# A change to a kernel

A Trainium2 kernel in raw Bass. Each change is traced through the code before it is run; then its result is given, and at the end why.

## The inputs

From the reference program:

~~~python
D_MODEL = 1024
BATCH = 1
SEQ = 512
DEPTH = 1
DEC_BATCH = 8
DEC_SEQ = 1
PAST_LEN = 4096
PAGE_SIZE = 128
N_META = 16
MIX_WIDTH = D_MODEL
SSM_WIDTH = MIX_WIDTH // 2
CONV_WIDTH = MIX_WIDTH - SSM_WIDTH
SSM_GROUP_CH = 16
SSM_GROUPS = SSM_WIDTH // SSM_GROUP_CH
SSM_STATE = 64
CONV_HEADS = 8
CONV_HEAD_DIM = CONV_WIDTH // CONV_HEADS
CONV_K = 3
N_EXPERTS = 32
TOP_K = 4
D_FF = D_MODEL
SWIGLU_LIMIT = 7.0
SWIGLU_ALPHA = 1.702
MOE_BLOCK = 128
EPS = 1e-5
DT_MIN = 1e-3
DT_MAX = 1e-1
kernel_name = "hymba_s5_shortconv_moe_step"
~~~

The reference program's inputs, by name, type and shape:

~~~text
x_prompt: float32 [1, 512, 1024]
x_sample: float32 [8, 1, 1024]
state_ssm_re: float32 [1, 8, 32, 64]
state_ssm_im: float32 [1, 8, 32, 64]
state_conv: float32 [1, 8, 2, 512]
meta_tokens: float32 [16, 1024]
norm_mix: float32 [1, 1024]
w_in: float32 [1, 1024, 2048]
ssm_a_re: float32 [1, 32, 64]
ssm_a_im: float32 [1, 32, 64]
ssm_log_dt: float32 [1, 32]
ssm_b_re: float32 [1, 32, 64, 16]
ssm_b_im: float32 [1, 32, 64, 16]
ssm_c_re: float32 [1, 32, 16, 64]
ssm_c_im: float32 [1, 32, 16, 64]
ssm_d: float32 [1, 512]
w_glu: float32 [1, 512, 512]
b_glu: float32 [1, 512]
conv_w: float32 [1, 3, 512]
norm_out_ssm: float32 [1, 512]
norm_out_conv: float32 [1, 512]
w_out: float32 [1, 1024, 1024]
norm_ffn: float32 [1, 1024]
w_router: float32 [1, 1024, 32]
b_router: float32 [1, 32]
w_gate_up: float32 [1, 32, 1024, 2048]
b_gate_up: float32 [1, 32, 2048]
w_down: float32 [1, 32, 1024, 1024]
b_down: float32 [1, 32, 1024]
norm_final: float32 [1024]
~~~

## The kernel

This version passes the check below. Parts that the changes do not touch are left out, as marked.

~~~python
import math
from contextlib import ExitStack
import concourse.bass as bass
from concourse import mybir
F32 = mybir.dt.float32
F32R = mybir.dt.float32r
BF16 = mybir.dt.bfloat16
I32 = mybir.dt.int32
U32 = mybir.dt.uint32
ALU = mybir.AluOpType
ACT = mybir.ActivationFunctionType
AX_X = mybir.AxisListType.X
P = 128
D = 1024
KD = D // P
NMETA, SEQ, NDEC = 16, 512, 8
NPROMPT = NMETA + SEQ
TOK = NPROMPT + NDEC
NT = (TOK + P - 1) // P
LAST = TOK - (NT - 1) * P
W = 512
MT = W // P
# ... lines 23 to 29 left out
E = 32
TOPK = 4
FF = D
# ... lines 33 to 35 left out
GROUP = 4
NOVER = ((TOK * TOPK + E * (P - 1)) // P - E + GROUP) // GROUP * GROUP
UNITS = 24
LOADS = 8
SLOTS = 6
MISS = 4096.0
HALF = 264
REST = TOK - HALF
def rows(i):
    return P if i < NT - 1 else LAST
# ... lines 46 to 49 left out
    done(nc.vector.tensor_scalar(t, t, -0.5, 1.5, ALU.mult, ALU.add))
    return nc.vector.tensor_tensor(r, r, t, ALU.mult)
def hybrid_step(nc, a, out):
# ... lines 53 to 59 stand in the diff
            return stack.enter_context(nc.sbuf_tensor(name, shape, dt))
        def sem(name):
            return ctx.enter_context(nc.semaphore(name))
        bank = [ctx.enter_context(nc.psum_tensor(f"bank{i}", [P, 512], F32)) for i in range(8)]
        keep = {
            "x": sb(ctx, "x", [P, NT, D]),
            "ident": sb(ctx, "ident", [P, P]),
            "ones": sb(ctx, "ones_col", [P, 1]),
            "conv_ss": sb(ctx, "conv_ss", [P, NT]),
                "ring_lo": sb(ctx, "ring_lo", [P, 16, 1024]),
        }
        with ExitStack() as st:
            mid = {
                "ymix": sb(st, "ymix", [P, MT, TOK]),
                "cmix": sb(st, "cmix", [P, MT, TOK]),
                "w_out": sb(st, "w_out", [P, KD, D]),
            }
            with ExitStack() as s1:
                mixer(nc, a, out, scratch, s1, sb, sem, bank, keep, mid)
            with ExitStack() as s2:
                tables = loop_tables(s2, sb)
                with ExitStack() as s3:
                    router(nc, a, scratch, s3, sb, sem, bank, keep, mid, tables)
                landed = keep["landed"]
                experts(nc, a, scratch, s2, sb, sem, bank, keep, mid, tables, landed)
        with ExitStack() as s4:
            combine(nc, a, out, scratch, s4, sb, sem, keep)
def mixer(nc, a, out, scratch, stack, sb, sem, bank, keep, mid):
    def buf(name, shape, dt=F32):
        return sb(stack, name, shape, dt)
    x, ident = keep["x"], keep["ident"]
    pcol = buf("pcol", [P, 36])
    flat = keep["ring_lo"][:, :, :].rearrange("p a b -> p (a b)")
# ... lines 93 to 110 left out
    hT = buf("hT", [P, KD, TOK])
    hflat = hT[:, :, :].rearrange("p k t -> p (k t)")
    csq = hflat[:, MT * TOK:2 * MT * TOK]
# ... lines 114 to 117 left out
    zg = buf("zg", [P, MT, TOK + 2])
# ... lines 119 to 121 left out
    xs = [xs0[:, 0:D], ublk_flat[:, 0:D]]
    junk = ublk_flat[:, D:2 * D]
# ... lines 124 to 135 left out
    tmp = buf("tmp", [P, 2 * TOK])
# ... lines 137 to 141 left out
    cbl = ublk_flat[0:2 * NDEC, 2 * D:2 * D + W]
    cbt = buf("cbt", [P, MT, 2 * NDEC])
    crow = ct[:, :, :, :].rearrange("p r g h -> p (r g h)")[0:2 + NDEC, :]
    ones = keep["ones"][:, :]
# ... lines 146 to 148 left out
    names = ("ident cleared prow_in prow_psum pcol a_in dt_exp arow a_psum par exps b_in c_in c_psum ct "
             "s0_psum s0_done cb_in cb_psum cbt ss var root rstd xs xT_psum hT proj u_stored u_blk_in apow "
             "p_ready q_ready pt_psum wb k_psum k_sb toep v_psum v "
             "state_in y_psum y_blk yt_psum y_ch st_ready st_psum sttr crow_psum crow "
             "csq gel_in gel_sig y_gelu glu_psum glu_sig out_done cz").split()
    s = {n: sem("m_" + n) for n in names}
    x_in = [sem(f"m_x_in{i}") for i in range(NT)]
    w_in_in = [sem(f"m_w_in{i}") for i in range(4)]
    wglu_in = sem("m_wglu")
    proj_free = [sem("m_proj_free0"), sem("m_proj_free1")]
    dve_step, pool_step = sem("m_dve_step"), sem("m_pool_step")
    keep["wout_in"] = [sem("wout_in0"), sem("wout_in1")]
    keep["x_again"] = sem("x_again")
# ... lines 162 to 165 left out
    block = stack.enter_context(nc.Block())
    @block.sync
    def _(sp):
# ... lines 169 to 185 left out
        sp.dma_start(scratch["u"].rearrange("(m p) t c -> p m (t c)", p=P),
# ... lines 187 to 189 left out
        u_src = scratch["u"].rearrange("(g h) t c -> t h g c", h=GCH)
# ... lines 191 to 200 left out
        for r, (p_out, s_out) in enumerate((("re_p", "re_s"), ("im_p", "im_s"))):
# ... lines 202 to 208 left out
        for b in range(2):
# ... lines 210 to 213 left out
            sp.dma_start(mid["w_out"][:, b * MT:(b + 1) * MT], w_out_src[b]).then_inc(keep["wout_in"][b], 16)
        for i in range(NT - 1):
            load_x(i, keep["x_again"])
        sp.wait_ge(s["out_done"], 7 * 16)
    @block.scalar
    def _(act):
# ... lines 220 to 226 left out
        for i in range(NT):
            n = rows(i)
            act.wait_ge(x_in[i], 32 if i in (0, NT - 1) else 16)
            nc.scalar.activation(junk[0:n], x[0:n, i, :], ACT.Square, accum_out=ss[0:n, i:i + 1]).then_inc(s["ss"], 1)
            act.wait_ge(s["var"], i + 1)
            nc.scalar.activation(ss[0:n, NT + i:NT + i + 1], ss[0:n, i:i + 1], ACT.Sqrt).then_inc(s["root"], 1)
# ... lines 233 to 240 left out
        nc.scalar.activation(sm[:, 1, :], par[:, 2, :], ACT.Exp, scale=float(CH)).then_inc(s["exps"], 1)
        act.wait_ge(s["cleared"], 1)
        for n, m in enumerate(ORDER):
# ... lines 244 to 252 left out
            else:
                dst = zg[:, m - 4, 2:2 + TOK]
                nc.scalar.activation(dst[:, 0:HALF], b0[:, 0:HALF], ACT.Copy)
                nc.scalar.activation(dst[:, HALF:TOK], b1[:, 0:REST], ACT.Copy).then_inc(proj_free[n % 2], 1)
# ... lines 257 to 268 left out
        nc.scalar.activation(csq, mid["cmix"][:, :, :].rearrange("p m t -> p (m t)"), ACT.Square).then_inc(s["csq"], 1)
# ... lines 270 to 288 left out
        act.wait_ge(keep["wout_in"][0], 16)
# ... lines 290 to 297 left out
    def _(pool):
        nc.gpsimd.memset(ident[:], 0.0).then_inc(pool_step, 1)
        pool.wait_ge(pool_step, 1)
        nc.gpsimd.affine_select(out=ident[:], in_=ident[:], compare_op=ALU.not_equal, fill=1.0, base=0,
                                pattern=[[-1, P]], channel_multiplier=1).then_inc(s["ident"], 1)
        for r, n in enumerate(("ssm_b_re", "ssm_b_im")):
            for g2 in range(2):
                pool.dma_start(bt[g2 * NS:(g2 + 1) * NS, r], a[n][0].rearrange("(g a) n h -> a n g h", a=2)[g2]).then_inc(s["b_in"], 16)
        for r, n in enumerate(("ssm_c_re", "ssm_c_im")):
# ... lines 307 to 310 left out
        for r, n in enumerate(("state_ssm_re", "state_ssm_im")):
# ... lines 312 to 323 left out
        steps = pool_step
        n = 1
        for t in range(CH):
            ar = apow[:, 0, t + 1, :].unsqueeze(2).to_broadcast([P, GP, GCH])
            ai = apow[:, 1, t + 1, :].unsqueeze(2).to_broadcast([P, GP, GCH])
# ... lines 329 to 343 left out
    def _(pe):
# ... lines 345 to 347 left out
        def x_transposes(i):
            n = rows(i)
            pe.wait_ge(s["xs"], i + 1)
            if i >= 2:
                pe.wait_ge(s["hT"], 2 * (i - 1))
            for k in range(KD):
                last = nc.tensor.transpose(bank[4 + 2 * (i % 2) + k // 4][:, (k % 4) * P:(k % 4) * P + n],
                                           xs[i % 2][0:n, k * P:(k + 1) * P], ident[0:n, 0:n])
            last.then_inc(s["xT_psum"], 1)
        for i in range(NT):
            x_transposes(i)
# ... lines 359 to 392 left out
        for n, m in enumerate(ORDER):
# ... lines 394 to 396 left out
            for k in range(KD):
                wk = w_in[:, m // 4, k, (m % 4) * P:(m % 4 + 1) * P]
                nc.tensor.matmul(bank[2 * (n % 2)][:, 0:HALF], wk, hT[:, k, 0:HALF], start=(k == 0), stop=(k == KD - 1))
                last = nc.tensor.matmul(bank[2 * (n % 2) + 1][:, 0:REST], wk, hT[:, k, HALF:TOK], start=(k == 0), stop=(k == KD - 1))
# ... lines 401 to 471 left out
        for i in range(NT):
            nc.tensor.matmul(bank[6][0:rows(i), 3 * P + i:3 * P + i + 1], csq[:, i * P:i * P + rows(i)], ones[:, 0:1], start=True, stop=True)
# ... lines 474 to 497 left out
    def _(dve):
        count = [0]
        def done(ins):
            count[0] += 1
            ins.then_inc(dve_step, 1)
            dve.wait_ge(dve_step, count[0])
# ... lines 504 to 520 left out
        nc.vector.memset(ones, 1.0)
        dve.wait_ge(s["pcol"], 1)
        def take_hT(i):
            n = rows(i)
            dve.wait_ge(s["xT_psum"], i + 1)
            for q in range(2):
                tt(hT[:, 4 * q:4 * q + 4, i * P:i * P + n],
                   bank[4 + 2 * (i % 2) + q][:].rearrange("p (k t) -> p k t", k=4)[:, :, 0:n],
                   pcol[:, NM + 4 * q:NM + 4 * q + 4].unsqueeze(2).to_broadcast([P, 4, n]), ALU.mult).then_inc(s["hT"], 1)
        for i in range(NT):
            n = rows(i)
            dve.wait_ge(s["ss"], i + 1)
            ts(ss[0:n, i:i + 1], ss[0:n, i:i + 1], 1.0 / D, ALU.mult, EPS, ALU.add).then_inc(s["var"], 1)
            dve.wait_ge(s["root"], i + 1)
# ... lines 535 to 539 left out
        for j in range(2):
            last = tt(arow[:, 2 + j, :].rearrange("g (a n) -> g a n", a=2), arow[:, j, :].rearrange("g (a n) -> g a n", a=2),
                      dtrow[:].unsqueeze(2).to_broadcast([GP, 2, NS]), ALU.mult)
# ... lines 543 to 550 left out
        c2 = float(math.floor((2 * math.pi - c1) * 2 ** 20) / 2 ** 20)
# ... lines 552 to 587 left out
        for h in (1, 2, 4):
            hi = [apow[:, c, h, :].unsqueeze(1).to_broadcast([P, h, GP]) for c in range(2)]
# ... lines 590 to 597 left out
        while have < NCH:
            n = min(have, NCH - have)
            hi = [rot[:, c, :, have - 1:have].to_broadcast([P, GP, n]) for c in range(2)]
# ... lines 601 to 620 left out
        cmul(bbar[:, 0], bbar[:, 1], cr.unsqueeze(2).to_broadcast([P, GP, GCH]), ci.unsqueeze(2).to_broadcast([P, GP, GCH]),
# ... lines 622 to 639 left out
        done(nc.vector.tensor_copy(rho_v, rho.unsqueeze(2).to_broadcast([P, GP, NCH])))
        nc.vector.memset(rho_v[:, :, 0:1], 0.0).then_inc(s["s0_done"], 1)
        for i in range(CH):
            ar = apow[:, 0, CH - 1 - i, :].unsqueeze(2).to_broadcast([P, GP, GCH])
            ai = apow[:, 1, CH - 1 - i, :].unsqueeze(2).to_broadcast([P, GP, GCH])
# ... lines 645 to 647 left out
        for m in range(MT):
# ... lines 649 to 652 left out
            tt(zg[:, m, 2 + HALF:2 + TOK], zg[:, m, 2 + HALF:2 + TOK], bank[2 * (n % 2) + 1][:, 0:REST], ALU.mult).then_inc(proj_free[n % 2], 1)
# ... lines 654 to 656 left out
            acc, accd = conv[:, 0:NPROMPT], conv[:, NPROMPT:TOK]
            old = cbt[:, m, :].rearrange("p (b k) -> p k b", k=2)
            ts(acc, zg[:, m, 0:NPROMPT], w[0], ALU.mult)
            done(ts(accd, old[:, 0], w[0], ALU.mult))
            stt(acc, zg[:, m, 1:1 + NPROMPT], w[1], acc, ALU.mult, ALU.add)
            done(stt(accd, old[:, 1], w[1], accd, ALU.mult, ALU.add))
            done(stt(conv, zg[:, m, 2:2 + TOK], w[2], conv, ALU.mult, ALU.add))
        def conv_gate_out(m):
# ... lines 665 to 667 left out
            tt(mid["cmix"][:, m, HALF:TOK], mid["cmix"][:, m, HALF:TOK], bank[2 * (n % 2) + 1][:, 0:REST], ALU.mult).then_inc(proj_free[n % 2], 1)
# ... lines 669 to 692 left out
        ab = [apow[:, c, 1, :].unsqueeze(2).to_broadcast([P, GP, NDEC]) for c in range(2)]
# ... lines 694 to 700 left out
        done(tt(csq[:, 0:2 * TOK], csq[:, 0:2 * TOK], csq[:, 2 * TOK:4 * TOK], ALU.add))
        tt(csq[:, 0:TOK], csq[:, 0:TOK], csq[:, TOK:2 * TOK], ALU.add).then_inc(s["csq"], 1)
# ... lines 703 to 708 left out
        nc.vector.tensor_copy(keep["conv_ss"][:, 0:NT - 1], bank[6][:, 3 * P:3 * P + NT - 1])
        nc.vector.tensor_copy(keep["conv_ss"][0:LAST, NT - 1:NT], bank[6][0:LAST, 3 * P + NT - 1:3 * P + NT])
# ... lines 711 to 723 left out
        for m in range(MT):
            dve.wait_ge(s["glu_sig"], 2 * (m + 1))
            tt(mid["ymix"][:, m, 0:NPROMPT].rearrange("p (c t) -> p t c", t=CH), yv[:, m, :, 0:NCH], gel_v(gel)[:, m, :, 0:NCH], ALU.mult)
            tt(mid["ymix"][:, m, NPROMPT:TOK], yv[:, m, 0, DEC0:YC], gel_v(gel)[:, m, 0, DEC0:YC], ALU.mult)
# ... lines 728 to 739 stand in the diff
        src = a["w_gate_up"][0].rearrange("e (p k) n -> e p k n", p=P)[e, :, 2 * j:2 * j + 2, :]
        dst = keep["ring_lo"][:, 4 * j:4 * j + 4, :].rearrange("p (k u) n -> p k (u n)", k=2)
    else:
# ... lines 743 to 746 left out
def router(nc, a, scratch, stack, sb, sem, bank, keep, mid, tb):
    def buf(name, shape, dt=F32):
        return sb(stack, name, shape, dt)
    x, ident = keep["x"], keep["ident"]
    ymix, cmix, w_out = mid["ymix"], mid["cmix"], mid["w_out"]
    sq = buf("sq", [P, MT, TOK])
    gffn = buf("gffn", [P, D])
    hf = buf("hf", [P, 2, D])
# ... lines 755 to 757 left out
    ones = buf("ones", [P, P])
# ... lines 759 to 762 left out
    jk = buf("jk", [P, D], BF16)
    lg = buf("lg", [P, NT, E])
    top = buf("top", [P, NT, 8])
    topi = buf("topi", [P, NT, 8], U32)
    topf = buf("topf", [P, NT, 8])
    iota_i = buf("iota_i", [P, P], I32)
    eqk = buf("eqk", [P, NT, E, TOPK])
    mask = buf("mask", [P, NT, E])
    mask_b = buf("mask_b", [P, NT, E], BF16)
    gate = buf("gate", [P, NT, E])
    gsum = buf("gsum", [P, NT])
    cum = buf("cum", [P, NT, E])
    tokv = buf("tokv", [P, NT])
# ... lines 776 to 783 stand in the diff
    bsrc = (a["b_gate_up"][0], a["b_down"][0])
    bias_src = []
    for h in range(NB):
        lo, hi, split = h * HB, (h + 1) * HB, 2 * FF
        pieces = [(bsrc[0][:, lo:min(hi, split)], 0)] if lo < split else []
        if hi > split:
            pieces.append((bsrc[1][:, max(lo - split, 0):hi - split], max(split - lo, 0)))
        bias_src.append(pieces)
# ... lines 792 to 798 stand in the diff
    TILES = [NT - 1] + list(range(NT - 1))
    block = stack.enter_context(nc.Block())
    @block.sync
    def _(sp):
        sp.dma_start(w_r[:], a["w_router"][0].rearrange("(p k) e -> p k e", p=P)).then_inc(s["wr_in"], 16)
        sp.dma_start(b_r[:], a["b_router"]).then_inc(s["wr_in"], 16)
        sp.dma_start(gffn[:], a["norm_ffn"].to_broadcast([P, D])).then_inc(s["gffn_in"], 16)
        for j in range(4):
            weight_load(sp, a, keep, mid, 0, j).then_inc(keep["landed"][j], 16)
        for q, i in enumerate(TILES):
            if q == NT - 1:
                sp.wait_ge(s["mm"], 2 * NT)
                for j in (4, 5):
# ... lines 812 to 821 stand in the diff
        steps = [0]
        def done(ins):
            steps[0] += 1
            ins.then_inc(s["pool_step"], 1)
            pool.wait_ge(s["pool_step"], steps[0])
        g.iota(iota_i[:], pattern=[[1, P]], base=0, channel_multiplier=0)
        g.iota(tok_i[:], pattern=[[P, NT]], base=0, channel_multiplier=1).then_inc(s["tabs"], 1)
        for h in range(NB):
# ... lines 830 to 834 left out
            if h == 0:
                done(g.memset(tb["pick_row"][:], 0.0))
                for q in range(3):
                    v = tb["pick_row"][q * 32:(q + 1) * 32]
                    done(g.affine_select(out=v, in_=v, compare_op=ALU.not_equal, fill=1.0, base=0,
                                         pattern=[[-1, E]], channel_multiplier=1))
    @block.scalar
    def _(act):
        nc.scalar.activation(sq[:], ymix[:], ACT.Square).then_inc(s["sq"], 1)
        act.wait_ge(s["mix_var"], 1)
        nc.scalar.activation(ssq[:, 0], ssq[:, 2], ACT.Sqrt).then_inc(s["mix_root"], 1)
        for q, i in enumerate(TILES):
            n = rows(i)
            act.wait_ge(s["x_new"], 2 * (q + 1))
            nc.scalar.activation(jk[0:n], x[0:n, i, :], ACT.Square, accum_out=ss2[0:n, 2, i:i + 1]).then_inc(s["xsq"], 1)
# ... lines 850 to 856 left out
        act.wait_ge(s["sub"], NT)
        nc.scalar.activation(gate[:], gate[:], ACT.Exp).then_inc(s["exp"], 1)
    @block.tensor
    def _(pe):
        def ssm_sums():
            pe.wait_ge(s["sq"], 2)
            for i in range(NT):
                last = nc.tensor.matmul(bank[7][0:rows(i), i:i + 1], sq[:, 0, i * P:i * P + rows(i)], keep["ones"][:, 0:1], start=True, stop=True)
            last.then_inc(s["sums"], 1)
        def route(q):
            i, n = TILES[q], rows(TILES[q])
# ... lines 868 to 878 left out
            nc.tensor.matmul(o, ones[0:1, 0:n], b_r[:], start=False, stop=True).then_inc(s["logits"], 1)
        for b in range(2):
            pe.wait_ge(keep["wout_in"][b], 16)
        for q, i in enumerate(TILES):
            n = rows(i)
            for h in range(2):
                if q >= 1:
                    pe.wait_ge(mm_free[h], q)
                for c, src in enumerate((ymix, cmix)):
# ... lines 888 to 899 left out
        pe.wait_ge(s["mask"], NT)
        pe.wait_ge(s["rows"], 1)
# ... lines 902 to 907 left out
        last.then_inc(s["rank_psum"], 1)
    @block.vector
    def _(dve):
        v = nc.vector
        steps = [0]
        def done(ins):
            steps[0] += 1
            ins.then_inc(s["step"], 1)
            dve.wait_ge(s["step"], steps[0])
        def bias_parts(h):
            dve.wait_ge(s["bias_in"], 48 * sum(bias_pieces[0:h + 1]))
            out_b = tb["bias"][:, h * HB:(h + 1) * HB]
# ... lines 920 to 926 left out
        v.memset(ones[:], 1.0)
# ... lines 928 to 931 left out
        dve.wait_ge(s["sq"], 1)
        done(v.tensor_tensor(sq[:, 0:2, :], sq[:, 0:2, :], sq[:, 2:4, :], ALU.add))
        v.tensor_tensor(sq[:, 0, :], sq[:, 0, :], sq[:, 1, :], ALU.add).then_inc(s["sq"], 1)
        dve.wait_ge(s["sums"], 1)
        for i in range(NT):
            n = rows(i)
            v.tensor_scalar(ssq[0:n, 2, 2 * i:2 * i + 1], bank[7][0:n, i:i + 1], 1.0 / W, EPS, ALU.mult, ALU.add)
            last = v.tensor_scalar(ssq[0:n, 2, 2 * i + 1:2 * i + 2], keep["conv_ss"][0:n, i:i + 1], 1.0 / W, EPS, ALU.mult, ALU.add)
        last.then_inc(s["mix_var"], 1)
        dve.wait_ge(s["mix_root"], 1)
        refine_rsqrt(nc, done, ssq[:, 0], ssq[:, 1], ssq[:, 2]).then_inc(s["rows"], 1)
        dve.wait_ge(s["rows"], 1)
        dve.wait_ge(s["tabs"], 1)
        v.tensor_copy(tb["iota_s"][:], iota_i[:])
        done(v.tensor_copy(tokv[:], tok_i[:]))
        v.tensor_scalar(valid[:], tokv[:], float(TOK), None, ALU.is_lt)
        v.tensor_scalar(tri[:], tb["iota_s"][:], tokv[:, 0:1], None, ALU.is_gt)
        rank, slotval = tb["rank"], tb["slotval"]
        v.memset(rank[:], -1.0)
# ... lines 951 to 959 stand in the diff
            dve.wait_ge(s["logits"], q + 1)
            done(v.tensor_copy(lg[0:n, i, :], bank[6 + q % 2][0:n, 0:E]))
            done(v.max(out=top[:, i, :], in_=lg[:, i, :]))
            done(v.max_index(out=topi[:, i, :], in_max=top[:, i, :], in_values=lg[:, i, :]))
            v.tensor_tensor(gate[:, i, :], lg[:, i, :], top[:, i, 0:1].to_broadcast([P, E]), ALU.subtract).then_inc(s["sub"], 1)
            done(v.tensor_copy(topf[:, i, :], topi[:, i, :]))
            done(v.tensor_tensor(eqk[:, i], iota_e.unsqueeze(2).to_broadcast([P, E, TOPK]),
                                 topf[:, i, 0:TOPK].unsqueeze(1).to_broadcast([P, E, TOPK]), ALU.is_equal))
# ... lines 968 to 974 stand in the diff
            n = rows(i)
            for h in range(2):
                dve.wait_ge(s["mm"], 2 * q + h + 1)
# ... lines 978 to 983 left out
            v.tensor_scalar(ss2[0:n, 2, i:i + 1], ss2[0:n, 2, i:i + 1], 1.0 / D, EPS, ALU.mult, ALU.add).then_inc(s["x_var"], 1)
# ... lines 985 to 991 left out
                                   op0=ALU.mult, op1=ALU.mult).then_inc(s["hf"], 1)
            if q < NB:
                bias_parts(q)
# ... lines 995 to 1001 stand in the diff
        done(v.tensor_scalar(gsum[:], gsum[:], 1e-30, None, ALU.max))
# ... lines 1003 to 1009 stand in the diff
        dve.wait_ge(s["rank_psum"], 1)
        done(v.tensor_scalar(cum[:], bank[7][:, 0:NT * E].rearrange("p (i e) -> p i e", i=NT), 1.0, None, ALU.add))
        done(v.tensor_tensor(cum[:], cum[:], mask[:], ALU.mult))
        v.tensor_scalar(rank[:], cum[:], -1.0, None, ALU.add)
        c, extra, upto = cnt[:, 0, :], cnt[:, 1, :], cnt[:, 2, :]
        done(v.tensor_copy(c, bank[7][:, NT * E:(NT + 1) * E]))
        done(v.tensor_scalar(extra, c, float(P), None, ALU.is_gt))
# ... lines 1017 to 1032 stand in the diff
        return sb(stack, name, shape, dt)
    ident = keep["ident"]
    ring_lo, ring_hi = keep["ring_lo"], mid["w_out"]
    w_hi = buf("w_hi", [P, SLOTS, 1024], F32R)
    w_lo = buf("w_lo", [P, SLOTS, 1024], F32R)
# ... lines 1038 to 1040 left out
    h_lo = buf("h_lo", [P, KD, P], F32R)
    yflat = mid["ymix"][:, :, :].rearrange("p m t -> p (m t)")
    cflat = mid["cmix"][:, :, :].rearrange("p m t -> p (m t)")
# ... lines 1044 to 1051 stand in the diff
    s = {n: sem("e_" + n) for n in (
        "w_hi w_lo w_used onehot sel_psum sel idx x_in xT_psum x_hi x_lo gu_psum gu_read g_min sig h hT_psum h_hi h_lo "
        "y_psum y_sb y_stored y_out y_free curd turns".split())}
    block = stack.enter_context(nc.Block())
    gu = ring_lo[:, :, :].rearrange("p (k u) (f n) -> p k u f n", k=KD, f=2)
# ... lines 1057 to 1060 left out
    def high(j):
        return w_hi[:, j % SLOTS, :].rearrange("p (u n) -> p u n", u=2)
    def low(j):
        return w_lo[:, j % SLOTS, :].rearrange("p (u n) -> p u n", u=2)
    def overflow(eng, work):
        with eng.Fori(0, NOVER // GROUP) as g:
            some = eng.value_load(tb["over_i"][0:1, 1, bass.ds(g * GROUP, 1)], min_val=0, max_val=1)
            with eng.If(some > 0):
                with eng.Fori(0, GROUP) as i:
                    b = g * GROUP + i
                    active = eng.value_load(tb["over_i"][0:1, 1, bass.ds(b, 1)], min_val=0, max_val=1)
                    with eng.If(active > 0):
                        work(b)
    def over_expert(eng, b):
        return eng.value_load(tb["over_i"][0:1, 0, bass.ds(b, 1)], min_val=0, max_val=E - 1)
    @block.sync
    def _(sp):
        def load(e, q):
            for j in range(LOADS):
                sp.wait_ge(s["w_lo"], UNITS * q + (8 + 2 * j + 2 - UNITS))
                weight_load(sp, a, keep, mid, e, j).then_inc(landed[j], 16)
        with sp.Fori(1, E) as e:
            load(e, e)
        overflow(sp, lambda b: load(over_expert(sp, b), b + E))
    @block.gpsimd
    def _(pool):
# ... lines 1087 to 1089 left out
        def gather(q):
            pool.wait_ge(s["idx"], q + 1)
            pool.sem_inc(s["turns"], 1)
            nc.gpsimd.indirect_dma_start(xg, None, scratch["hf"], bass.IndirectOffsetOnAxis(ap=idx_next[:, 0:1].bitcast(U32), axis=0),
                                         bounds_check=TOK - 1, oob_is_err=False).then_inc(s["x_in"], 16)
# ... lines 1095 to 1112 stand in the diff
        def split(q, j, first=False):
            if j % 2 == 0 and (j < 8 or j >= 16):
                act.wait_ge(landed[j // 2 if j < 8 else j // 2 - 4], 16 * q + 16)
            if not first:
                act.wait_ge(s["w_used"], UNITS * q + (j + 1 - SLOTS))
            nc.scalar.activation(high(j), raw(j), ACT.Copy).then_inc(s["w_hi"], 1)
        def take_x(q):
            act.wait_ge(s["xT_psum"], q + 1)
            for h in range(2):
                nc.scalar.activation(x_hi[:, 4 * h:4 * h + 4, :].rearrange("p k t -> p (k t)"), bank[h][:], ACT.Copy).then_inc(s["x_hi"], 1)
        def gated(q, half):
            act.wait_ge(s["g_min"], 2 * q + half + 1)
            nc.scalar.activation(g_sb, g_sb, ACT.Gelu_apprx_sigmoid).then_inc(s["sig"], 1)
# ... lines 1126 to 1132 stand in the diff
                elif j == 17:
                    take_h(q, 0)
                elif j == 20:
                    gated(q, 1)
# ... lines 1137 to 1146 stand in the diff
            act.wait_ge(s["curd"], q + 1)
            for h in range(2):
                last = nc.scalar.activation(yo[:, h * 512:(h + 1) * 512], bank[4 + h][:], ACT.Copy, scale=gate_cur[:, 0:1])
            last.then_inc(s["y_sb"], 1)
# ... lines 1151 to 1157 stand in the diff
        act.sem_inc(s["y_free"], 1)
        nc.scalar.preload_act_table(ACT.Gelu_apprx_sigmoid)
        for j in range(SLOTS):
            split(0, j, first=True)
        take_x(0)
        with act.Fori(0, E - 1) as e:
            body(e, True)
        body(E - 1, False)
        overflow(act, over)
    @block.tensor
    def _(pe):
# ... lines 1169 to 1175 stand in the diff
            pe.wait_ge(s["x_in"], 16 * q + 16)
            for k in range(KD):
                last = nc.tensor.transpose(bank[k // 4][:, (k % 4) * P:(k % 4 + 1) * P], xg[:, k * P:(k + 1) * P], ident[:])
            last.then_inc(s["xT_psum"], 1)
# ... lines 1180 to 1184 left out
        def products(q, j):
            v_hi, v_lo, k, b = (x_hi, x_lo, j % 8, 2 * (j // 8)) if j < 16 else (h_hi, h_lo, j - 16, 4)
            pe.wait_ge(s["w_lo"], UNITS * q + (j + 1))
            for first, (v, part) in ((True, (v_hi, high)), (False, (v_hi, low)), (False, (v_lo, high))):
                for u in range(2):
                    last = nc.tensor.matmul(bank[b + u][:], v[:, k, :], part(j)[:, u, :], start=(k == 0 and first), stop=False)
            last.then_inc(s["w_used"], 1)
        def add_bias(e, b, cols, done):
            for u in range(2):
# ... lines 1194 to 1219 stand in the diff
                    half = j // 8
# ... lines 1221 to 1235 stand in the diff
        v = nc.vector
        def pick(e, base):
            v.scalar_tensor_tensor(out=onehot, in0=tb["rank"][:, :, bass.ds(e, 1)].to_broadcast([P, NT, P]), scalar=base,
                                   in1=tb["iota_s"][:].unsqueeze(1).to_broadcast([P, NT, P]),
# ... lines 1240 to 1253 stand in the diff
            v.tensor_tensor(low(j), raw(j), high(j).bitcast(F32), ALU.subtract).then_inc(s["w_lo"], 1)
        def take_x(q):
            for h in range(2):
                dve.wait_ge(s["x_hi"], 2 * q + h + 1)
                c = slice(4 * h, 4 * h + 4)
                last = v.tensor_tensor(x_lo[:, c, :].rearrange("p k t -> p (k t)"), bank[h][:],
                                       x_hi[:, c, :].rearrange("p k t -> p (k t)").bitcast(F32), ALU.subtract)
            last.then_inc(s["x_lo"], 1)
# ... lines 1262 to 1266 left out
        def swiglu(q, half):
            dve.wait_ge(s["gu_psum"], 2 * q + half + 1)
            g, u = g_sb, u_sb
            v.tensor_scalar(g, bank[2 * half][:], LIMIT, None, ALU.min).then_inc(s["g_min"], 1)
            v.tensor_scalar(u, bank[2 * half + 1][:], LIMIT, -LIMIT, ALU.min, ALU.max).then_inc(s["gu_read"], 1)
# ... lines 1272 to 1286 stand in the diff
                    swiglu(q, 1)
# ... lines 1288 to 1305 stand in the diff
        take_slots(0)
        for j in range(SLOTS):
# ... lines 1308 to 1337 stand in the diff
            sp.wait_ge(fin, q + 1)
            if i == 0:
                sp.dma_start(y_p[0:P - NMETA, :], of[NMETA:P, 0, :]).then_inc(stored, 16)
            elif i < NT - 1:
                sp.dma_start(y_p[i * P - NMETA:(i + 1) * P - NMETA, :], of[:, i, :]).then_inc(stored, 16)
            else:
                n = LAST - NDEC
                sp.dma_start(y_p[SEQ - n:SEQ, :], of[0:n, i, :]).then_inc(stored, 16)
                sp.dma_start(out["y_s"][:, 0, :], of[n:LAST, i, :]).then_inc(stored, 16)
# ... lines 1347 to 1356 stand in the diff
    def _(dve):
        v = nc.vector
        count = [0]
        def done(ins):
            count[0] += 1
            ins.then_inc(step, 1)
            dve.wait_ge(step, count[0])
        def variance(q):
            i, n = TILES[q], rows(TILES[q])
            dve.wait_ge(sq, q + 1)
            v.tensor_scalar(ssf[0:n, 2, i:i + 1], ssf[0:n, 2, i:i + 1], 1.0 / D, EPS, ALU.mult, ALU.add).then_inc(var, 1)
        def inverse(q):
            i, n = TILES[q], rows(TILES[q])
            dve.wait_ge(root, q + 1)
            done(refine_rsqrt(nc, done, ssf[0:n, 0, i:i + 1], ssf[0:n, 1, i:i + 1], ssf[0:n, 2, i:i + 1]))
        def output(q):
# ... lines 1373 to 1396 stand in the diff
        "b_gate_up", "w_down", "b_down", "norm_final"]
_OUTS = [("y_p", (1, SEQ, D)), ("y_s", (NDEC, 1, D)), ("re_p", (1, 1, GROUPS, NS)), ("im_p", (1, 1, GROUPS, NS)),
         ("conv_p", (1, 1, 2, W)), ("re_s", (1, NDEC, GROUPS, NS)), ("im_s", (1, NDEC, GROUPS, NS)), ("conv_s", (1, NDEC, 2, W))]
def kernel(**inputs):
# ... lines 1401 to 1405 left out
    for name in _INS:
        v = np.ascontiguousarray(inputs[name])
        arrays[f"in_{name}"] = v
        a[name] = nc.dram_tensor(f"in_{name}", v.shape, mybir.dt.from_np(v.dtype), kind="ExternalInput").ap()
    out = {n: nc.dram_tensor(f"out_{n}", shape, F32, kind="ExternalOutput").ap() for n, shape in _OUTS}
# ... lines 1411 to 1413 left out
~~~

## The check

Each version is built for the chip and then run in the instruction-level simulator with its race detector on. The run must end, and the outputs must be finite and agree with the reference within bounds. A version can fail by a data race, a semaphore race, a deadlock, NaN or inf, wrong values, a read of memory that it has not written, or a refusal by the build. The simulator fills memory that was never written with NaN and refuses most reads of bytes that still belong to an earlier tile.

## Change 1, to the kernel above

~~~diff
--- before.py
+++ after.py
@@ -53,7 +53,7 @@
     scratch = {
         "u": nc.dram_tensor("u_shuffle", [W, CH, YC], F32).ap(),
         "hf": nc.dram_tensor("ffn_in", [TOK, D], F32).ap(),
-        "picked": nc.dram_tensor("expert_rows", [TOK * TOPK, D], F32).ap(),
+        "acc": nc.dram_tensor("token_sums", [TOK + P, D], F32).ap(),
     }
     with ExitStack() as ctx:
         def sb(stack, name, shape, dt=F32):
@@ -728,12 +728,13 @@
 def loop_tables(stack, sb):
     return {
         "rank": sb(stack, "rank", [P, NT, E]),
-        "slotval": sb(stack, "slotval", [P, NT, E, 3, 3], BF16),
+        "slotval": sb(stack, "slotval", [P, NT, E, 2, 3], BF16),
         "iota_s": sb(stack, "iota_s", [P, P]),
         "pick_row": sb(stack, "pick_row", [96, E], BF16),
         "bias": sb(stack, "bias", [96, 3 * FF], BF16),
-        "over_i": sb(stack, "over_i", [P, 2, NOVER], I32),
-        "over_base": sb(stack, "over_base", [P, NOVER]),
+        "over_i": sb(stack, "over_i", [P, 2, NOVER + 1], I32),
+        "over_base": sb(stack, "over_base", [P, NOVER + 1]),
+        "spare": sb(stack, "spare", [P, 1]),
     }
 def weight_load(eng, a, keep, mid, e, j):
     if j < 4:
@@ -776,8 +777,8 @@
     tok_i = buf("tok_i", [P, NT], I32)
     valid = buf("valid", [P, NT])
     cnt = buf("cnt", [P, 4, E])
-    om = buf("om", [P, 2, NOVER, E])
-    of = buf("of", [P, 4, NOVER])
+    om = buf("om", [P, 2, NOVER + 1, E])
+    of = buf("of", [P, 4, NOVER + 1])
     NB = 4
     HB = 3 * FF // NB
     bf = buf("bf", [96, HB])
@@ -792,7 +793,7 @@
     bias_pieces = [len(p) for p in bias_src]
     s = {n: sem("r_" + n) for n in (
         "bias_done consts gffn_in wr_in bias_in sq sums rows mix_var mix_root mm x_new xsq x_var x_root hf hfT_psum hfT logits "
-        "sub exp mask rank_psum step pool_step done tabs".split())}
+        "sub exp mask rank_psum acc_set step pool_step done tabs".split())}
     hf_stored = [sem("r_hf_stored0"), sem("r_hf_stored1")]
     mm_free = [sem("r_mm_free0"), sem("r_mm_free1")]
     keep["landed"] = [sem(f"landed{j}") for j in range(LOADS)]
@@ -812,10 +813,14 @@
                     weight_load(sp, a, keep, mid, 0, j).then_inc(keep["landed"][j], 16)
             sp.wait_ge(s["hf"], q + 1)
             sp.dma_start(scratch["hf"][i * P:i * P + rows(i), :], hf[0:rows(i), q % 2, :]).then_inc(hf_stored[q % 2], 16)
+            sp.dma_start(scratch["acc"][i * P:i * P + rows(i), :], x[0:rows(i), i, :]).then_inc(s["acc_set"], 16)
+            if i == 0:
+                sp.dma_start(scratch["acc"][TOK:TOK + P, :], x[:, 0, :]).then_inc(s["acc_set"], 16)
         for j in (6, 7):
             weight_load(sp, a, keep, mid, 0, j).then_inc(keep["landed"][j], 16)
         for c in range(2):
             sp.wait_ge(hf_stored[c], 16 * len(range(c, NT, 2)))
+        sp.wait_ge(s["acc_set"], 16 * (NT + 1))
     @block.gpsimd
     def _(pool):
         g = nc.gpsimd
@@ -951,9 +956,8 @@
         done(v.memset(slotval[:], 0.0))
         for i in range(NT):
             v.memset(slotval[:, i, :, 0, 0], i * P - MISS)
-            v.memset(slotval[:, i, :, 1, 0], TOPK * (i * P - MISS))
-        v.tensor_copy(slotval[:, :, :, 0, 1], tokv[:, 0:1].unsqueeze(2).to_broadcast([P, NT, E]))
-        done(v.tensor_scalar(slotval[:, :, :, 1, 1], tokv[:, 0:1].unsqueeze(2).to_broadcast([P, NT, E]), float(TOPK), None, ALU.mult))
+        v.tensor_scalar(tb["spare"][:], tokv[:, 0:1], float(TOK), None, ALU.add)
+        done(v.tensor_copy(slotval[:, :, :, 0, 1], tokv[:, 0:1].unsqueeze(2).to_broadcast([P, NT, E])))
         iota_e = tb["iota_s"][:, 0:E]
         def pick_experts(q):
             i, n = TILES[q], rows(TILES[q])
@@ -968,7 +972,6 @@
             done(v.tensor_reduce(mask[:, i, :], eqk[:, i], AX_X, ALU.add))
             done(v.tensor_scalar(mask[:, i, :], mask[:, i, :], valid[:, i:i + 1], None, ALU.mult))
             v.tensor_copy(mask_b[:, i, :], mask[:, i, :]).then_inc(s["mask"], 1)
-            done(v.tensor_tensor_scan(cum[:, i, :], ones[:, 0:E], mask[:, i, :], 0.0, ALU.mult, ALU.add))
         dve.wait_ge(s["gffn_in"], 16)
         dve.wait_ge(keep["x_again"], 16 * NT)
         for q, i in enumerate(TILES):
@@ -995,7 +998,6 @@
             if q >= 1:
                 pick_experts(q - 1)
         pick_experts(NT - 1)
-        v.tensor_scalar(slotval[:, :, :, 1, 2], cum[:], -1.0, None, ALU.add)
         dve.wait_ge(s["exp"], 1)
         done(v.tensor_tensor(gate[:], gate[:], mask[:], ALU.mult))
         done(v.tensor_reduce(gsum[:], gate[:], AX_X, ALU.add))
@@ -1003,7 +1005,7 @@
         done(v.reciprocal(gsum[:], gsum[:]))
         done(v.tensor_tensor(gate[:], gate[:], gsum[:].unsqueeze(2).to_broadcast([P, NT, E]), ALU.mult))
         for c in range(3):
-            part = slotval[:, :, :, 2, c]
+            part = slotval[:, :, :, 1, c]
             done(v.tensor_copy(part, gate[:]))
             if c < 2:
                 done(v.tensor_tensor(gate[:], gate[:], part, ALU.subtract))
@@ -1017,16 +1019,16 @@
         for t in range(2, NT):
             done(v.scalar_tensor_tensor(out=extra, in0=c, scalar=float(t * P), in1=extra, op0=ALU.is_gt, op1=ALU.add))
         done(v.tensor_tensor_scan(upto, ones[:, 0:E], extra, 0.0, ALU.mult, ALU.add))
-        b_no = tb["iota_s"][:, 0:NOVER]
-        done(v.tensor_tensor(om[:, 0], upto.unsqueeze(1).to_broadcast([P, NOVER, E]),
-                             b_no.unsqueeze(2).to_broadcast([P, NOVER, E]), ALU.is_le))
+        b_no = tb["iota_s"][:, 0:NOVER + 1]
+        done(v.tensor_tensor(om[:, 0], upto.unsqueeze(1).to_broadcast([P, NOVER + 1, E]),
+                             b_no.unsqueeze(2).to_broadcast([P, NOVER + 1, E]), ALU.is_le))
         v.tensor_reduce(of[:, 0, :], om[:, 0], AX_X, ALU.add)
-        done(v.tensor_tensor(om[:, 1], om[:, 0], extra.unsqueeze(1).to_broadcast([P, NOVER, E]), ALU.mult))
+        done(v.tensor_tensor(om[:, 1], om[:, 0], extra.unsqueeze(1).to_broadcast([P, NOVER + 1, E]), ALU.mult))
         done(v.tensor_reduce(of[:, 1, :], om[:, 1], AX_X, ALU.add))
         done(v.tensor_tensor(of[:, 2, :], b_no, of[:, 1, :], ALU.subtract))
         v.tensor_scalar(tb["over_base"][:], of[:, 2, :], 1.0, float(P), ALU.add, ALU.mult)
         v.tensor_scalar(tb["over_i"][:, 0, :], of[:, 0, :], float(E - 1), None, ALU.min)
-        v.tensor_tensor(tb["over_i"][:, 1, :], upto[:, E - 1:E].to_broadcast([P, NOVER]), b_no, ALU.is_gt).then_inc(s["done"], 1)
+        v.tensor_tensor(tb["over_i"][:, 1, :], upto[:, E - 1:E].to_broadcast([P, NOVER + 1]), b_no, ALU.is_gt).then_inc(s["done"], 1)
         dve.wait_ge(s["done"], 1)
 def experts(nc, a, scratch, stack, sb, sem, bank, keep, mid, tb, landed):
     def buf(name, shape, dt=F32):
@@ -1044,8 +1046,8 @@
     xg, yo = yflat[:, 0:D], yflat[:, D:2 * D]
     g_sb, u_sb, h_sb = (cflat[:, c * 512:(c + 1) * 512] for c in range(3))
     onehot = cflat[:, 1536:1536 + NT * P // 2].bitcast(BF16).rearrange("p (i s) -> p i s", i=NT)
-    idx_next = buf("idx_next", [P, 2], I32)
-    sel = buf("sel", [P, 3])
+    idx_next = buf("idx_next", [P, 1], I32)
+    sel = buf("sel", [P, 2])
     row_cur = buf("row_cur", [P, 1], I32)
     gate_cur = buf("gate_cur", [P, 1])
     zero = buf("zero", [P, 1])
@@ -1095,18 +1097,17 @@
         def scatter(q):
             pool.wait_ge(s["y_sb"], q + 1)
             pool.sem_inc(s["turns"], 1)
-            nc.gpsimd.indirect_dma_start(scratch["picked"], bass.IndirectOffsetOnAxis(ap=row_cur[:, 0:1].bitcast(U32), axis=0), yo, None,
-                                         bounds_check=TOK * TOPK - 1, oob_is_err=False).then_inc(s["y_stored"], 16)
+            nc.gpsimd.indirect_dma_start(scratch["acc"], bass.IndirectOffsetOnAxis(ap=row_cur[:, 0:1].bitcast(U32), axis=0), yo, None,
+                                         bounds_check=TOK + P - 1, oob_is_err=True, compute_op=ALU.add).then_inc(s["y_stored"], 16)
             pool.wait_ge(s["y_stored"], 16 * q + 16)
             pool.sem_inc(s["y_out"], 1)
         def over(b):
-            gather(b + E)
+            gather(b + E + 1)
             scatter(b + E)
         gather(0)
-        with pool.Fori(0, E - 1) as e:
+        with pool.Fori(0, E) as e:
             gather(e + 1)
             scatter(e)
-        scatter(E - 1)
         overflow(pool, over)
     @block.scalar
     def _(act):
@@ -1126,7 +1127,7 @@
         def take_h(q, half):
             act.wait_ge(s["hT_psum"], 2 * q + half + 1)
             nc.scalar.activation(h_hi[:, 4 * half:4 * half + 4, :].rearrange("p k t -> p (k t)"), bank[6 + half][:], ACT.Copy).then_inc(s["h_hi"], 1)
-        def body(q, nxt):
+        def body(q, ahead):
             for j in range(SLOTS, UNITS):
                 if j == 13:
                     gated(q, 0)
@@ -1137,10 +1138,11 @@
                 elif j == 22:
                     take_h(q, 1)
                 split(q, j)
-            if nxt:
-                for j in range(SLOTS):
-                    if j == 1:
-                        take_x(q + 1)
+            if ahead:
+                split(q + 1, 0)
+            take_x(q + 1)
+            if ahead:
+                for j in range(1, SLOTS):
                     split(q + 1, j)
             act.wait_ge(s["y_psum"], q + 1)
             act.wait_ge(s["y_out"], q + 1)
@@ -1151,7 +1153,6 @@
             act.wait_ge(s["y_sb"], q + 1)
             act.sem_inc(s["y_free"], 1)
         def over(b):
-            take_x(b + E)
             for j in range(SLOTS):
                 split(b + E, j)
             body(b + E, False)
@@ -1169,7 +1170,7 @@
         def select(e, q):
             pe.wait_ge(s["onehot"], q + 1)
             for i in range(NT):
-                last = nc.tensor.matmul(bank[7][:, 0:9], onehot[:, i, :], tb["slotval"][:, i, bass.ds(e, 1), :, :].rearrange("p a b c -> p (a b c)"),
+                last = nc.tensor.matmul(bank[7][:, 0:6], onehot[:, i, :], tb["slotval"][:, i, bass.ds(e, 1), :, :].rearrange("p a b c -> p (a b c)"),
                                         start=(i == 0), stop=(i == NT - 1))
             last.then_inc(s["sel_psum"], 1)
         def x_transposes(q):
@@ -1194,26 +1195,24 @@
                 last = nc.tensor.matmul(bank[b + u][:], tb["pick_row"][:, bass.ds(e, 1)].to_broadcast([96, P]),
                                         tb["bias"][:, cols[u]:cols[u] + 512], start=False, stop=True)
             last.then_inc(done, 1)
-        def body(q, e, nxt):
+        def body(q, e, e_next):
             pe.wait_ge(s["x_lo"], q + 1)
             for j in range(UNITS):
                 if j in (0, 8):
                     pe.wait_ge(s["gu_read"], 2 * q + j // 8 + 1)
-                if j == 8 and nxt:
-                    select(e + 1, q + 1)
+                if j == 8:
+                    select(e_next, q + 1)
                 if j == 12:
                     h_transposes(q, 0)
                 if j == 16:
                     pe.wait_ge(s["h_lo"], 2 * q + 1)
                     pe.wait_ge(s["y_free"], q + 1)
                 if j == 18:
-                    if nxt:
-                        pe.wait_ge(s["idx"], q + 2)
+                    pe.wait_ge(s["idx"], q + 2)
                     h_transposes(q, 1)
                 if j == 20:
-                    if nxt:
-                        pe.wait_ge(s["gu_read"], 2 * q + 3)
-                        x_transposes(q + 1)
+                    pe.wait_ge(s["gu_read"], 2 * q + 3)
+                    x_transposes(q + 1)
                     pe.wait_ge(s["h_lo"], 2 * q + 2)
                 products(q, j)
                 if j in (7, 15):
@@ -1221,15 +1220,12 @@
                     add_bias(e, 2 * half, (half * 512, FF + half * 512), s["gu_psum"])
             add_bias(e, 4, (2 * FF, 2 * FF + 512), s["y_psum"])
         def over(b):
-            e = over_expert(pe, b)
-            select(e, b + E)
-            x_transposes(b + E)
-            body(b + E, e, False)
+            body(b + E, over_expert(pe, b), over_expert(pe, b + 1))
         select(0, 0)
         x_transposes(0)
         with pe.Fori(0, E - 1) as e:
-            body(e, e, True)
-        body(E - 1, E - 1, False)
+            body(e, e, e + 1)
+        body(E - 1, E - 1, over_expert(pe, 0))
         overflow(pe, over)
     @block.vector
     def _(dve):
@@ -1240,14 +1236,13 @@
                                    op0=ALU.subtract, op1=ALU.is_equal).then_inc(s["onehot"], 1)
         def take_slots(q):
             dve.wait_ge(s["sel_psum"], q + 1)
-            v.tensor_reduce(sel[:], bank[7][:, 0:9].rearrange("p (a c) -> p a c", a=3), AX_X, ALU.add).then_inc(s["sel"], 1)
+            v.tensor_reduce(sel[:], bank[7][:, 0:6].rearrange("p (a c) -> p a c", a=2), AX_X, ALU.add).then_inc(s["sel"], 1)
             dve.wait_ge(s["sel"], q + 1)
-            v.tensor_scalar(idx_next[:, 0:1], sel[:, 0:1], MISS, None, ALU.add)
-            v.tensor_scalar(idx_next[:, 1:2], sel[:, 1:2], TOPK * MISS, None, ALU.add).then_inc(s["idx"], 1)
+            v.tensor_scalar(idx_next[:], sel[:, 0:1], MISS, tb["spare"][:, 0:1], ALU.add, ALU.min).then_inc(s["idx"], 1)
         def keep_slots(q):
             dve.wait_ge(s["y_out"], q + 1)
-            v.tensor_copy(row_cur[:], idx_next[:, 1:2])
-            v.tensor_copy(gate_cur[:], sel[:, 2:3]).then_inc(s["curd"], 1)
+            v.tensor_copy(row_cur[:], idx_next[:])
+            v.tensor_copy(gate_cur[:], sel[:, 1:2]).then_inc(s["curd"], 1)
             dve.wait_ge(s["curd"], q + 1)
         def split(q, j):
             dve.wait_ge(s["w_hi"], UNITS * q + (j + 1))
@@ -1272,15 +1267,13 @@
             dve.wait_ge(s["gu_read"], 2 * q + half + 3)
             dve.wait_ge(s["sig"], 2 * q + half + 1)
             v.scalar_tensor_tensor(out=h_sb, in0=u, scalar=1.0, in1=g, op0=ALU.add, op1=ALU.mult).then_inc(s["h"], 1)
-        def body(q, e, nxt):
-            if nxt:
-                pick(e + 1, zero[:, 0:1])
+        def body(q, e_next, base, ahead):
+            pick(e_next, base)
             for j in range(SLOTS, UNITS):
                 if j == 13:
                     swiglu(q, 0)
                     keep_slots(q)
-                    if nxt:
-                        take_slots(q + 1)
+                    take_slots(q + 1)
                 elif j == 17:
                     take_h(q, 0)
                 elif j == 20:
@@ -1288,18 +1281,16 @@
                 elif j == 22:
                     take_h(q, 1)
                 split(q, j)
-            if nxt:
-                for j in range(SLOTS):
-                    if j == 1:
-                        take_x(q + 1)
+            if ahead:
+                split(q + 1, 0)
+            take_x(q + 1)
+            if ahead:
+                for j in range(1, SLOTS):
                     split(q + 1, j)
         def over(b):
-            pick(over_expert(dve, b), tb["over_base"][:, bass.ds(b, 1)])
-            take_slots(b + E)
-            take_x(b + E)
             for j in range(SLOTS):
                 split(b + E, j)
-            body(b + E, 0, False)
+            body(b + E, over_expert(dve, b + 1), tb["over_base"][:, bass.ds(b + 1, 1)], False)
         v.memset(zero[:], 0.0).then_inc(s["gu_read"], 2)
         dve.wait_ge(s["gu_read"], 2)
         pick(0, zero[:, 0:1])
@@ -1308,30 +1299,25 @@
             split(0, j)
         take_x(0)
         with dve.Fori(0, E - 1) as e:
-            body(e, e, True)
-        body(E - 1, E - 1, False)
+            body(e, e + 1, zero[:, 0:1], True)
+        body(E - 1, over_expert(dve, 0), tb["over_base"][:, 0:1], False)
         overflow(dve, over)
 def combine(nc, a, out, scratch, stack, sb, sem, keep):
     x = keep["x"]
-    ring = keep["ring_lo"][:, :, :].rearrange("p (b k) n -> p b k n", k=TOPK)
-    NB = 4
     gfin = sb(stack, "gfin", [P, D])
     ssf = sb(stack, "ssf", [P, 3, NT])
     jf = sb(stack, "jf", [P, D])
     of = sb(stack, "of_fin", [P, NT, D])
-    g_in, summed, sq, var, root, fin, stored, step = (sem("c_" + n) for n in "g_in summed sq var root fin stored step".split())
-    rows_in = [sem(f"c_rows{i}") for i in range(NB)]
+    g_in, sq, var, root, fin, stored, step = (sem("c_" + n) for n in "g_in sq var root fin stored step".split())
+    rows_in = [sem(f"c_rows{i}") for i in range(NT)]
     block = stack.enter_context(nc.Block())
-    picked = scratch["picked"].rearrange("(t k) n -> t k n", k=TOPK)
     outs = 1 + (NT - 2) + 2
     TILES = [NT - 1] + list(range(NT - 1))
     @block.sync
     def _(sp):
         for q, i in enumerate(TILES):
-            if q >= NB:
-                sp.wait_ge(summed, q - NB + 1)
-            sp.dma_start(ring[0:rows(i), q % NB], picked[i * P:i * P + rows(i)]).then_inc(rows_in[q % NB], 16)
-            if q == 0:
+            sp.dma_start(x[0:rows(i), i, :], scratch["acc"][i * P:i * P + rows(i)]).then_inc(rows_in[i], 16)
+            if q == 1:
                 sp.dma_start(gfin[:], a["norm_final"].unsqueeze(0).to_broadcast([P, D])).then_inc(g_in, 16)
         y_p = out["y_p"][0]
         for q, i in enumerate(TILES):
@@ -1347,10 +1333,15 @@
         sp.wait_ge(stored, 16 * outs)
     @block.scalar
     def _(act):
+        def square(q):
+            i, n = TILES[q], rows(TILES[q])
+            act.wait_ge(rows_in[i], 16)
+            nc.scalar.activation(jf[0:n], x[0:n, i, :], ACT.Square, accum_out=ssf[0:n, 2, i:i + 1]).then_inc(sq, 1)
+        square(0)
         for q, i in enumerate(TILES):
             n = rows(i)
-            act.wait_ge(summed, q + 1)
-            nc.scalar.activation(jf[0:n], x[0:n, i, :], ACT.Square, accum_out=ssf[0:n, 2, i:i + 1]).then_inc(sq, 1)
+            if q + 1 < NT:
+                square(q + 1)
             act.wait_ge(var, q + 1)
             nc.scalar.activation(ssf[0:n, 0, i:i + 1], ssf[0:n, 2, i:i + 1], ACT.Sqrt).then_inc(root, 1)
     @block.vector
@@ -1373,24 +1364,14 @@
             i, n = TILES[q], rows(TILES[q])
             v.scalar_tensor_tensor(out=of[0:n, i, :], in0=x[0:n, i, :], scalar=ssf[0:n, 0, i:i + 1], in1=gfin[0:n, :],
                                    op0=ALU.mult, op1=ALU.mult).then_inc(fin, 1)
-        for q, i in enumerate(TILES):
-            n = rows(i)
-            dve.wait_ge(rows_in[q % NB], 16 * (q // NB + 1))
-            r = ring[0:n, q % NB]
-            v.tensor_tensor(r[:, 0], r[:, 0], r[:, 1], ALU.add)
-            if q >= 1:
-                variance(q - 1)
-            done(v.tensor_tensor(r[:, 2], r[:, 2], r[:, 3], ALU.add))
-            done(v.tensor_tensor(r[:, 0], r[:, 0], r[:, 2], ALU.add))
-            v.tensor_tensor(x[0:n, i, :], x[0:n, i, :], r[:, 0], ALU.add).then_inc(summed, 1)
+        variance(0)
+        for q in range(NT):
+            if q + 1 < NT:
+                variance(q + 1)
+            inverse(q)
             if q == 0:
                 dve.wait_ge(g_in, 16)
-            else:
-                inverse(q - 1)
-                output(q - 1)
-        variance(NT - 1)
-        inverse(NT - 1)
-        output(NT - 1)
+            output(q)
 _INS = ["x_prompt", "x_sample", "state_ssm_re", "state_ssm_im", "state_conv", "meta_tokens", "norm_mix", "w_in",
         "ssm_a_re", "ssm_a_im", "ssm_log_dt", "ssm_b_re", "ssm_b_im", "ssm_c_re", "ssm_c_im", "ssm_d", "w_glu", "b_glu",
         "conv_w", "norm_out_ssm", "norm_out_conv", "w_out", "norm_ffn", "w_router", "b_router", "w_gate_up",
~~~

### Trace

1. Inventory of the diff, in order.
 - DRAM: `picked` becomes `acc` [TOK+P, D] = [664, 1024].
 - Tables: `slotval` last dims 3,3 become 2,3; `over_i` and `over_base` gain one column (21); new `spare` [P,1].
 - Router: `om`, `of` gain a column; new semaphore `acc_set`; new SP stores of `x` to `acc`; `cum` scan and the TOPK row values go; gate parts move to index 1; `b_no` is 21 wide.
 - Experts: `idx_next` [P,1], `sel` [P,2]; an accumulating scatter; gather runs one block ahead everywhere; the `nxt` conditionals go; bank 7 select is 6 columns; overflow uses `b + 1`.
 - Combine: `x` is reloaded from `acc`; the ring sums and `summed` go; squares run one tile ahead; `rows_in` has NT entries.

2. Constants. TOK = 536, NT = 5, LAST = 24. NOVER = (6208//128 - 32 + 4)//4*4 = 20. The widest new index is `b + 1` = 20, inside 21 columns; `iota_s` has 128. Space: `slotval` drops from 2880 to 1920 bytes a partition, while `om` grows by 256, `of` by 16, `over_i` by 8, `over_base` by 4 and `spare` by 4. The total shrinks.

3. Initialising `acc`. SP waits `s["hf"], q + 1`; DVE has finished updating x tile i before that. Tiles go 4,0,1,2,3, writing rows 512:536, 0:128 and so on. At i = 0 rows 536:664 come from `x[:, 0, :]`, all 128 partitions loaded. Six DMAs share `acc_set`; is a partial count ever trusted? The only wait is for 16 * 6 = 96, the full sum. Every row of `acc` is written before the experts block, which follows the same block end that already orders `hf` before the gather.

4. Row index values. An occupied slot sums `i * P - MISS` and the token's partition number: -4096+128i and 0..127 are exact in bf16. Adding 4096 gives token t ≤ 535; `min` with `spare` = 536+p leaves t. An empty slot sums 0, giving min(4096, 536+p) = 536+p, at most 663, which is the bound TOK+P-1. So `oob_is_err=True` never fires. `spare` is written from `tokv` after `tokv`'s `done`, and the next `done` on the same queue follows it. An immediate and one [P,1] fp32 pointer scalar are legal in one instruction.

5. Duplicate destinations. The Trainium skill says that a repeated index in one accumulating scatter lands only one addend. Within one expert block each token occupies one slot, and spare rows differ by p. No index repeats.

6. Overlapping accumulates. The Trainium skill also says that an accumulate reads and later writes with nothing held between, so two scatters in flight could lose sums when a token has two experts. Pool does `pool.wait_ge(s["y_stored"], 16 * q + 16)` before `y_out` and before the next scatter. One scatter is in flight at a time, and the semaphore has no second user.

7. Empty rows in gather. Index 536+p exceeds the bound TOK-1 and is skipped, as 4096 was before; `xg` keeps its old bytes, later those of earlier gathers, finite. Their gate is 0, so 0 is added to a spare row, which nobody reads.

8. Gather/scatter counts. Pool: gather(0); then for e = 0..31 gather(e+1), scatter(e). gather(32) waits idx ≥ 33. Who raises it? DVE `body(E - 1, over_expert(dve, 0), ...)` now always calls `take_slots(q + 1)`, the 33rd. It needs `sel_psum` 33 from PE's j == 8 `select(e_next, q + 1)`, which needs onehot 33 from `pick` at the body's start. PE j == 20 then waits x_in ≥ 16*32+16, met by gather(32).
 Cycle check: `keep_slots(31)` wants y_out 32; the line that seeds `y_out` is left out, but act's same wait already used that base. With base 1 it means scatter(30), which Pool issues before gather(32). No cycle.

9. Overflow path. In over(b), q = b+32. The block's selection came from the preceding body, with `over_expert(b)` and `over_base[b]` by DVE and the same expert by PE. Active blocks are contiguous from 0, so q advances without a gap. Pool's gather(b+33), scatter(b+32) match.
 Past the last active block, say b+1 = total: `of[0]` is 32, clipped to 31, and the base is 128. Expert 31's overflow tokens may be selected again. Does that double count? The selection is only gathered; its scatter needs another active over(b), so nothing is added.

10. Act and DVE order. With `ahead`: split 0, take_x(q+1), splits 1 to 5, as before on both engines. At body 31: take_x(32), then y. Act's take_x(32) waits xT_psum 33, which PE issues before products(31, 20), without needing y of 31. PE's j = 16 wait `y_free` 32 was satisfied by act's previous body. over(0) then starts with splits; `w_used` 24*32+(j-5) has been raised by body 31. No stall.

11. Bank reuse. Banks 0,1: x_transposes(q+1) waits gu_read 2q+3, which is half 0's read. The next products wait x_lo q+2, so both act and DVE have read the banks. Bank 7: select at j = 8 follows the earlier `h_lo` 2q wait; h_transposes(q,1) waits idx q+2, so `sel` has been reduced. `x_hi` is overwritten only after transposes behind all products j ≤ 15, and TensorE matmuls complete in program order.

12. `idx_next`, `sel`, `row_cur`, `gate_cur`. take_slots(q+1) overwrites `sel` and `idx_next` after `keep_slots(q)` and its `curd` wait. gather(q)'s offsets were consumed, since gu_psum for q implies x_in. `row_cur` waits `y_out`, which follows the DMA. The reorderings are covered.

13. Removed router work. `cum` is now first written by the whole-tile `tensor_scalar` from bank 7; no earlier reader is printed. The lost `done` after `mask_b` guarded only the scan; PE waits `s["mask"], NT`.

14. Combine. Act: square(0), square(1), wait var 1, sqrt 0, square(2). DVE: variance(0), variance(1), inverse(0), output(0). Every wait is fed: var 1 needs sq 1; variance(1) needs sq 2, issued before act's wait; root 1 follows. At the last trip q = 4 no square is issued and var 5 came from DVE's q = 3 trip. `rows_in[i]` has one DMA each, and DVE's reads of x follow through sq.
 A suspicion: square(0) and square(1) both write `jf` with no wait between. Nothing reads `jf`, and ScalarE is stated to be strict FIFO, so the two writes share one ordered queue; the accumulator columns differ. This is the one access that a stricter detector might name.

15. Semaphores. Router adds one and combine keeps twelve.

16. Weighing. No certain fault appears. The riskiest new access is the accumulating scatter to shared `acc` rows, closed by `pool.wait_ge(s["y_stored"], 16 * q + 16)` and the distinct `spare` rows. A smaller doubt is `jf`. The forecast is that the version will pass.

Verdict before the run: it passes the check (chance of passing: 82 in 100).

### Result

The version failed with a data race.

~~~text
RaceCondition: Single-core race (core 0)
WRITE(jf) without proper synchronization with prior op WRITE(jf) which is Activation instruction #1179, but this WRITE is only synchronized with Activation instructions through #1178.
Prior Instruction I-4677 : ACT Activation wait:S[c_rows4]>=16 out=[dt.float32@jf_set:[[1024, 24], [1, 1024]], dt.float32@ssf_set+14:[[15, 24], [1, 1]]] in=[dt.float32@x_set+4096:[[5120, 24], [1, 1024]], 0, 1, 0] func=ActivationFunctionType.Square  update:S[c_sq]++1
Current Instruction I-4679 : ACT Activation wait:S[c_rows0]>=16 out=[dt.float32@jf_set:[[1024, 128], [1, 1024]], dt.float32@ssf_set+10:[[15, 128], [1, 1]]] in=[dt.float32@x_set:[[5120, 128], [1, 1024]], 0, 1, 0] func=ActivationFunctionType.Square  update:S[c_sq]++1
~~~

## Trying a fix

Step 14 found this: its two unguarded writes of `jf` are I-4677, `square(0)` on `c_rows4` (24 rows, #1179), and I-4679, `square(1)` on `c_rows0` (128 rows), synchronized only through #1178. Each square needs the previous one's completion, which `sq` counts.

~~~diff
--- before.py
+++ after.py
@@ -1337,4 +1337,6 @@
             i, n = TILES[q], rows(TILES[q])
             act.wait_ge(rows_in[i], 16)
+            if q >= 1:
+                act.wait_ge(sq, q)
             nc.scalar.activation(jf[0:n], x[0:n, i, :], ACT.Square, accum_out=ssf[0:n, 2, i:i + 1]).then_inc(sq, 1)
         square(0)
~~~

Before `square(q)` writes `jf`, `sq` must be at least q, so all earlier squares have completed; only they raise `sq`, hence no deadlock. Squares are still issued one tile ahead, and no space is added. The race stood in combine, after the expert block, so earlier accesses likely passed the detector. What remains is a wrong value from the accumulating scatter or the overflow selection, which the trace found sound. Chance of passing: 89 in 100.

The patched version passed the check.

The pass confirms that waiting on `sq` closes the race and that no further fault stopped the check; it was not run on a chip. The patch cures the fault: every pair of neighbouring squares is now ordered by completion. It gives up any overlap between neighbouring squares, but still issues each later square before the `var` wait of the tile before it. `act.wait_ge(sq, q + 1)` before `square(q + 1)` in the loop would order the same pairs.

## Why change 1 failed

The rule comes from the message: a second ScalarE write to the same bytes, even though it follows the first in one queue, needs a wait or an explicit drain that covers the first one's completion. The rule does not reach the matmuls in `products`: they write one bank again and again with no wait between them, and the check passes them. Before the change each square was followed by `act.wait_ge(var, q + 1)`, and `variance(q)` waits for `sq` to reach q + 1, so the previous square had finished.

Only the checker objects: no printed line reads `jf` and the accumulator columns differ, so no order of these writes alters an output. The Trainium skill calls ScalarE's queue strict FIFO but says that back-to-back ACTIVATEs overlap.

The trace in hindsight. Step 14 found the exact pair and closed it wrongly: "Nothing reads `jf`, and ScalarE is stated to be strict FIFO, so the two writes share one ordered queue". It took the order of the queue for an order of completion. That `jf` goes unread settles harm on a chip, not a detector that checks write against write.

Listing the waits between neighbours would have shown it. Between the first two squares only the load's `rows_in[i]` stands. Between `square(1)` and `square(2)` there is also `var` 1, which covers `square(0)` alone, so the slip repeats in later trips. Step 16 then called this "a smaller doubt" below the scatter, though the missing wait can be read from the printed lines. The counts in steps 2, 3 and 15 hold.

To carry over. When a loop is software-pipelined so that two instructions of one engine other than TensorE become neighbours, check that a wait or an explicit drain that covers the first one's completion, a wait directly or through another engine as `var` did, stands before the second writes the same scratch, even scratch that nobody reads: this check counts write against write, and ScalarE's FIFO queue does not satisfy it.
